# A change to a kernel

A Trainium2 kernel in Tile for eight cores. Each change is traced through the code before it is run; then its result is given, and at the end why.

## The inputs

From the reference program:

~~~python
D_MODEL = 1024
BATCH = 1
SEQ = 512
DEPTH = 1
MEM_LEN = 256
SSD_HEADS = 16
SSD_HEAD_DIM = 64
SSD_INNER = SSD_HEADS * SSD_HEAD_DIM
SSD_GROUPS = 2
SSD_HEADS_PER_GROUP = SSD_HEADS // SSD_GROUPS
SSD_STATE = 128
SSD_CONV = 4
SSD_CONV_DIM = SSD_INNER + 2 * SSD_GROUPS * SSD_STATE
SSD_CHUNK = 128
RET_HEADS = 8
RET_QK_DIM = 64
RET_V_DIM = 128
RET_QK = RET_HEADS * RET_QK_DIM
RET_INNER = RET_HEADS * RET_V_DIM
RET_CHUNK = 128
ROPE_BASE = 10000.0
MIX_WIDTH = SSD_INNER + RET_INNER
IN_SIZES = (SSD_INNER, SSD_CONV_DIM, SSD_HEADS, RET_QK, RET_QK, RET_INNER, RET_INNER)
IN_COLS = SSD_INNER + SSD_CONV_DIM + SSD_HEADS + 2 * RET_QK + 2 * RET_INNER
XATTN_HEADS = 4
XATTN_HEAD_DIM = D_MODEL // XATTN_HEADS
D_FF = 2752
FFN_CONV = 3
ALPHA = (2.0 * DEPTH) ** 0.25
BETA = (8.0 * DEPTH) ** -0.25
EPS = 1e-5
kernel_name = "hybrid_ssd_retention_deepnorm_layer"
_first_inputs = setup_float32
_narrow_inputs = setup_float32
~~~

The reference program's inputs, by name, type and shape, before any split over the cores:

~~~text
x: bfloat16 [1, 512, 1024]
mem: bfloat16 [1, 256, 1024]
w_in: bfloat16 [1, 1024, 5648]
ssd_conv_w: bfloat16 [1, 4, 1536]
ssd_conv_b: bfloat16 [1, 1536]
ssd_dt_bias: bfloat16 [1, 16]
ssd_a_log: bfloat16 [1, 16]
ssd_d: bfloat16 [1, 16]
ssd_norm_w: bfloat16 [1, 1024]
ret_gn_w: bfloat16 [1, 1024]
ret_gn_b: bfloat16 [1, 1024]
w_mix_out: bfloat16 [1, 2048, 1024]
ln1_g: bfloat16 [1, 1024]
ln1_b: bfloat16 [1, 1024]
w_xq: bfloat16 [1, 1024, 1024]
w_xk: bfloat16 [1, 1024, 1024]
w_xv: bfloat16 [1, 1024, 1024]
w_xo: bfloat16 [1, 1024, 1024]
ln2_g: bfloat16 [1, 1024]
ln2_b: bfloat16 [1, 1024]
w_ffn_up: bfloat16 [1, 1024, 5504]
b_ffn_up: bfloat16 [1, 5504]
ffn_conv_w: bfloat16 [1, 3, 5504]
ffn_conv_b: bfloat16 [1, 5504]
w_ffn_down: bfloat16 [1, 2752, 1024]
ln3_g: bfloat16 [1, 1024]
ln3_b: bfloat16 [1, 1024]
~~~

## The kernel

This version passes the check below. Parts that the changes do not touch are left out, as marked.

~~~python
import math
import numpy as np
import ml_dtypes
from concourse import mybir, bass
from concourse.libnrt import PhysicalAddress, get_dma_mask_from_physical, logical_to_physical_core_id
BF = mybir.dt.bfloat16
F32 = mybir.dt.float32
AF = mybir.ActivationFunctionType
OP = mybir.AluOpType
G = [list(range(8))]
ALPHA = 2.0 ** 0.25
EPS = 1e-5
ALLC = ("core_a", "core_b", "hbm")
PAIRC = ("core_a", "core_b")
SEGS = [(0, 115), (115, 115), (230, 114)]
WID = [512, 384, 256, 128]
def input_shard_spec():
    return {
        "mem": (None, "hbm", None),
        "w_xq": (None, None, PAIRC),
        "w_xk": (None, None, PAIRC),
        "w_xv": (None, None, PAIRC),
# ... lines 23 to 30 left out
def _tables():
# ... lines 32 to 34 left out
    cos = np.tile(np.cos(ang), (2, 1))
    sin = np.tile(np.sin(ang), (2, 1))
# ... lines 37 to 43 left out
    ident = np.eye(128)
    triu = np.triu(np.ones((128, 128)))
    rot = np.zeros((128, 128))
    for b in (0, 64):
        for i in range(32):
            rot[b + i + 32, b + i] = -1.0
            rot[b + i, b + i + 32] = 1.0
    cst = np.concatenate([ident, triu, rot, ident - 1.0 / 128], axis=1)
    p = np.arange(128)
    pair = (p[:, None] % 64 == p[None, :] % 64) / 1024.0
    sel = np.zeros((6, 2, 128))
# ... lines 55 to 57 left out
def kernel(tc, ins, outs):
    nc = tc.nc
    pe, act, dve, pool, sp = nc.tensor, nc.scalar, nc.vector, nc.gpsimd, nc.sync
    out = outs[0]
    pid = sp.partition_id()
    grp = (pid >> 2).with_bounds(min_val=0, max_val=1)
    tab_d, cst_d, pair_d, sel_d = [nc.inline_tensor(a, name=n) for a, n in zip(_tables(), ("rtab", "cmat", "pairmat", "selmat"))]
    W = {k: v[0] for k, v in ins.items()}
    with tc.sbuf_pool(name="sb", bufs=1) as sb, tc.psum_pool(name="ps", bufs=7) as pp, tc.psum_pool(name="pw", bufs=1) as pw:
        def S(name, shape, dt=BF, tag=None):
            return sb.tile(shape, dt, name=name, tag=tag or name)
        def P(shape, dt=F32):
            return pp.tile(shape, dt, name="ps", tag="ps")
        with tc.manual_schedule():
            x_t = S("x_t", [128, 4, 1024])
            cst = S("cst", [128, 512])
            w6 = {n: S("w_" + n, [128, 8, 128]) for n in ("xs", "B", "C", "qk", "z", "g")}
            wvdt = S("wvdt", [128, 8, 130])
            rows = S("rows", [16, 128])
            rowsb = S("rowsb", [16, 128])
# ... lines 78 to 82 left out
            wtile = pw.tile([128, 512], F32, name="warm")
            def warm(n):
                for _ in range(n):
                    pe.matmul(wtile[:], lhsT=cst[:, 0:128], rhs=xT[:, 0, :], start=True, stop=True)
            def win(dst, off, n):
                sp.dma_start(out=dst, in_=W["w_in"][:, bass.ds(off, n)].rearrange("(k p) c -> p k c", p=128))
            ppid = pool.partition_id()
            pgrp = (ppid >> 2).with_bounds(min_val=0, max_val=1)
            cw, cb = W["ssd_conv_w"], ins["ssd_conv_b"]
            offs = [ppid * 128, pgrp * 128 + 1024, pgrp * 128 + 1280]
            sp.dma_start(out=x_t[:, 0:2, :], in_=W["x"][0:256, :].rearrange("(t p) c -> p t c", p=128))
            act.dma_start(out=cst[:], in_=cst_d[:, :])
            act.dma_start(out=x_t[:, 2:4, :], in_=W["x"][256:512, :].rearrange("(t p) c -> p t c", p=128))
            act.preload_act_table_set("natural_log_exp_and_others")
            act.dma_start(out=dtb[:], in_=ins["ssd_dt_bias"][:, :].to_broadcast([128, 2]))
            selm = S("selm", [6, 2, 128])
            act.dma_start(out=selm[:], in_=sel_d[:, :, :])
            act.dma_start(out=alog[:], in_=ins["ssd_a_log"][:, :].to_broadcast([128, 2]))
            for i, o in enumerate(offs):
                pool.dma_start(out=rows[4 * i:4 * i + 4, :], in_=cw[:, bass.ds(o, 128)])
            for i, o in enumerate(offs):
                pool.dma_start(out=rows[12 + i:13 + i, :], in_=cb[:, bass.ds(o, 128)])
            win(wvdt[:, :, 128:130], pid * 2 + 2560, 2)
            win(wvdt[:, :, 0:128], pid * 128 + 3600, 128)
            win(w6["qk"][:, :, 0:64], pid * 64 + 2576, 64)
            win(w6["qk"][:, :, 64:128], pid * 64 + 3088, 64)
            win(w6["xs"][:], pid * 128 + 1024, 128)
            win(w6["B"][:], grp * 128 + 2048, 128)
            sp.dma_start(out=tabs[:], in_=tab_d[bass.ds(pid, 1), :, :, :].rearrange("o a p n -> p (o a) n"))
            win(w6["C"][:], grp * 128 + 2304, 128)
            win(w6["z"][:], pid * 128, 128)
            win(w6["g"][:], pid * 128 + 4624, 128)
            pool.dma_start(out=rowsb[8:9, :], in_=ins["ret_gn_w"][:, :])
            pool.dma_start(out=rowsb[9:10, :], in_=ins["ret_gn_b"][:, :])
            pool.dma_start(out=rowsb[10:11, :].rearrange("a (h p) -> a h p", h=2), in_=ins["ssd_d"][:, :].unsqueeze(2).to_broadcast([1, 2, 64]))
            pool.dma_start(out=rowsb[0:8, :], in_=W["ssd_norm_w"].rearrange("(r p) -> r p", p=128))
            pool.dma_start(out=pairm[:], in_=pair_d[:, :])
            for a in range(2):
                pool.dma_start(out=frow[5 * a:5 * a + 1, :], in_=ins["b_ffn_up"][:, bass.ds(ppid * 344 + 2752 * a, 344)])
                pool.dma_start(out=frow[5 * a + 1:5 * a + 4, :], in_=W["ffn_conv_w"][:, bass.ds(ppid * 344 + 2752 * a, 344)])
                pool.dma_start(out=frow[5 * a + 4:5 * a + 5, :], in_=ins["ffn_conv_b"][:, bass.ds(ppid * 344 + 2752 * a, 344)])
            mem_t = S("mem_t", [128, 1024])
            wk = S("wk", [128, 8, 256])
            wq = S("wq", [128, 8, 256])
            wv = S("wv", [128, 8, 256])
            sp.dma_start(out=mem_t[:], in_=W["mem"])
            for t, n in ((wk, "w_xk"), (wq, "w_xq"), (wv, "w_xv")):
                sp.dma_start(out=t[:], in_=W[n].rearrange("(k p) c -> p k c", p=128))
            wmix = S("wmix", [128, 16, 1024])
            for i in (2, 3, 0, 1):
                sp.dma_start(out=wmix[:, 4 * i:4 * i + 4, :], in_=W["w_mix_out"][512 * i:512 * i + 512, :].rearrange("(k p) c -> p k c", p=128))
            lnp = [S("lnp%d" % i, [128, 512], tag="lngate%d" % i if i in (2, 3) else None) for i in range(6)]
            def load_ln(i):
                n = ("ln1_g", "ln1_b", "ln2_g", "ln2_b", "ln3_g", "ln3_b")[i]
                for h in range(2):
                    sp.dma_start(out=lnp[i][64 * h:64 * h + 64, :], in_=ins[n][:, 512 * h:512 * h + 512].to_broadcast([64, 512]))
            ident, triu, rotm, cenm = (cst[:, 128 * i:128 * i + 128] for i in range(4))
            ones = S("ones", [128, 128])
            ones128 = S("ones128", [128, 128])
            onef = S("onef", [128, 1], F32)
            epsf = S("epsf", [128, 1], F32)
            pads = {n: S("pad" + n, [128, 515]) for n in ("xs", "B", "C")}
            dve.memset(ones[:], 1.0)
            dve.memset(ones128[:], 1.0 / 128)
            dve.memset(onef[:], 1.0)
# ... lines 148 to 164 left out
            dve.tensor_copy(xT[:, 4:6, :], xps[2][:])
            act.copy(xT[:, 6, :], xps[3][:, 0])
            dve.tensor_copy(xT[:, 7, :], xps[3][:, 1])
            vt = S("vt", [128, 4, 128])
            dtr = S("dtr", [128, 4, 2], F32)
            vps = []
            for t2 in range(2):
                ps = P([128, 2, 130])
                for tt in range(2):
                    t = 2 * t2 + tt
                    for k in range(8):
                        pe.matmul(ps[:, tt, :], lhsT=xT[:, k, 128 * t:128 * t + 128], rhs=wvdt[:, k, :], start=(k == 0), stop=(k == 7))
                dve.tensor_copy(dtr[:, 2 * t2:2 * t2 + 2, :], ps[:, :, 128:130])
                vps.append(ps)
            def projT(w):
                ps = P([128, 512])
                for k in range(8):
                    pe.matmul(ps[:], lhsT=w[:, k, :], rhs=xT[:, k, :], start=(k == 0), stop=(k == 7))
                return ps
# ... lines 184 to 193 left out
            for t2 in range(2):
                act.copy(vt[:, 2 * t2:2 * t2 + 2, :], vps[t2][:, :, 0:128])
            ps_qk = projT(w6["qk"])
            psr = P([128, 16], BF)
            pe.transpose(psr[:, 0:15], rows[0:15, :], ident[0:15, 0:15])
            prm = S("prm", [128, 16], F32)
            diag = S("diag", [128, 13, 128])
            dve.scalar_tensor_tensor(dt[:], dtr[:], 0.0, nab[:], OP.max, OP.add)
            dve.tensor_tensor(aneg[:], dt[:], ah[:].unsqueeze(1).to_broadcast([128, 4, 2]), OP.mult)
            dve.tensor_copy(ahi[:, 0], aneg[:])
            dve.tensor_tensor(ahi[:, 1], aneg[:], ahi[:, 0], OP.subtract)
            t12 = S("t12", [128, 2, 512])
            dve.tensor_tensor(t12[:, 0], ps_qk[:], tabs[:, 0], OP.mult)
            dve.tensor_tensor(t12[:, 1], ps_qk[:], tabs[:, 1], OP.mult)
            def conv_in(n, ps, eng):
                eng(pads[n][:, 3:515], ps[:])
            def diags(i):
                for q in range(4 * i, 4 * i + 4):
                    dve.tensor_scalar(diag[:, q, :], ident, prm[:, q:q + 1], None, OP.mult)
            def conv(i, n):
                ps2 = P([128, 512])
                for k in range(4):
                    pe.matmul(ps2[:], lhsT=diag[:, 4 * i + k, :], rhs=pads[n][:, k:k + 512], start=(k == 0), stop=(k == 3))
                return ps2
            def conv_out(i, n, ps2):
                o = S("o" + n, [128, 512])
                act.activation(o[:], ps2[:], AF.Silu, bias=prm[:, 12 + i:13 + i])
                return o
            conv_in("xs", projT(w6["xs"]), act.copy)
            psc = P([128, 4, 2])
            pe.matmul(psc[:], lhsT=triu, rhs=ahi[:, 0], start=True, stop=False)
            for i in range(2):
# ... lines 226 to 233 left out
            dve.tensor_tensor(acr[:], acsn[:], acp[:, :, 0], OP.subtract)
            dve.tensor_copy(acp[:, :, 1], acr[:])
            dve.tensor_tensor(acp[:, :, 2], acr[:], acp[:, :, 1], OP.subtract)
            dve.tensor_copy(prm[:, 0:15], psr[:, 0:15])
            pcv = {}
            def conv_pool(i, n):
                c = [S("pc%s%d" % (n, q), [128, 512], tag="pc%d" % q) for q in range(3)]
                for k in range(4):
                    pool.tensor_scalar(c[k % 2][:], pads[n][:, k:k + 512], prm[:, 4 * i + k:4 * i + k + 1], None, OP.mult)
                    if k:
                        pool.tensor_tensor(c[2][:], c[0][:] if k == 1 else c[2][:], c[k % 2][:], OP.add)
                return c[2]
            cv_xs = conv_pool(0, "xs")
            qk = S("qk", [64, 2, 512])
            for i in range(2):
                ps = P([128, 512])
                pe.matmul(ps[0:64, :], lhsT=ident[:, 64 * i:64 * i + 64], rhs=t12[:, 0], start=True, stop=False)
                pe.matmul(ps[0:64, :], lhsT=rotm[:, 64 * i:64 * i + 64], rhs=t12[:, 1], start=False, stop=True)
                act.copy(qk[:, i], ps[0:64, :])
            ps_B = projT(w6["B"])
            conv_in("B", ps_B, act.copy)
            pst = P([6, 512], BF)
            for j in range(4):
                pe.transpose(pst[:, 128 * j:128 * j + 128], acp[:, j].rearrange("p a h -> p (a h)"), ident)
            acrow = S("acrow", [6, 512])
            dve.tensor_copy(acrow[:], pst[:])
            offd = [512, 896, 1152]
            def cblocks(t):
                r = [(t[:, 128 * j:128 * j + 128], j, slice(128 * j, 128 * j + 128)) for j in range(4)]
                return r + [(t[:, offd[j]:offd[j] + 384 - 128 * j], j, slice(128 * j + 128, 512)) for j in range(3)]
            def causal(lhs, rhs, name, eng):
                dst = S(name, [128, 1280])
                for js, o0 in (((0, 1, 2, 3), 0), ((0,), 512), ((1, 2), 896)):
                    ps = P([128, 512])
                    o = 0
                    for j in js:
                        c0, n = (128 * j, 128) if o0 == 0 else (128 * j + 128, 384 - 128 * j)
                        pe.matmul(ps[:, o:o + n], lhsT=lhs[:, 128 * j:128 * j + 128], rhs=rhs[:, c0:c0 + n], start=True, stop=True, skip_group_check=True)
                        o += n
                    if o0 == 0:
                        dve.tensor_tensor(dst[:, 0:512].rearrange("p (j m) -> p j m", j=4), ps[:].rearrange("p (j m) -> p j m", j=4), triu.unsqueeze(1).to_broadcast([128, 4, 128]), OP.mult)
                    else:
                        eng(dst[:, o0:o0 + 384], ps[:, 0:384])
                return dst
            ST = causal(qk[:, 1], qk[:, 0], "ST", act.copy)
            E = S("E", [128, 2, 1280])
            dmx = S("dmx", [128, 2, 4, 128])
            for h in range(2):
# ... lines 282 to 285 left out
                for j in range(3):
                    act.activation(E[:, h, offd[j]:offd[j] + 384 - 128 * j], ps[:, 128 * j + 128:512], AF.Exp, bias=acsn[:, j, h:h + 1], scale=-1.0)
                act.activation(E[:, h, 0:512], dmx[:, h], AF.Exp, scale=-1.0)
            psr2 = P([128, 512])
            for i, (blk, j, cols) in enumerate(cblocks(ST[:])):
                pe.matmul(psr2[:, cols], lhsT=vt[:, j, :], rhs=blk, start=(i == 0), stop=True, skip_group_check=True)
            yrc = S("yrc", [128, 512])
            dve.tensor_copy(yrc[:], psr2[:])
            diags(1)
            ps_C = projT(w6["C"])
            psj = P([128, 512])
            pe.matmul(psj[:], lhsT=cenm, rhs=yrc[:], start=True, stop=True)
            sq = S("sq", [128, 512])
            act.activation(sq[:], psj[:], AF.Square)
            yrn = S("yrn", [128, 512])
            act.copy(yrn[:], psj[:])
            act.preload_act_table_set("silu_and_others")
            xs = conv_out(0, "xs", cv_xs)
            diags(2)
            conv_in("C", ps_C, dve.tensor_copy)
            bT = conv_out(1, "B", conv(1, "B"))
            psv = P([128, 4])
            for j in range(4):
                pe.matmul(psv[:, j:j + 1], lhsT=sq[:, 128 * j:128 * j + 128], rhs=ones128[:, 0:1], start=True, stop=True)
# ... lines 310 to 312 left out
            pool.tensor_tensor(rvs[:], rv[:], mhalf[:], OP.pow)
            psrb = P([128, 16], BF)
            pe.transpose(psrb[:, 0:11], rowsb[0:11, :], ident[0:11, 0:11])
            psf = P([128, 3, 10], BF)
            for i, (o, n) in enumerate(SEGS):
                pe.transpose(psf[0:n, i], frow[:, o:o + n], ident[0:10, 0:10])
            prb = S("prb", [128, 11], F32)
            dve.tensor_copy(prb[:], psrb[:, 0:11])
            dve.tensor_scalar(diag[:, 12, :], ident, prb[:, 10:11], None, OP.mult)
            cT = conv_out(2, "C", conv(2, "C"))
            ps_z = projT(w6["z"])
            psx = P([128, 4, 128], BF)
            for j in range(4):
                pe.transpose(psx[:, j], xs[:, 128 * j:128 * j + 128], ident)
            xdt = S("xdt", [128, 4, 2, 64])
            dve.tensor_tensor(xdt[:], psx[:].rearrange("p j (h d) -> p j h d", h=2), dt[:].unsqueeze(3).to_broadcast([128, 4, 2, 64]), OP.mult)
            GT = causal(bT, cT, "GT", act.copy)
            zs = S("zs", [128, 512])
            act.activation(zs[:], ps_z[:], AF.Silu)
            ps_g = projT(w6["g"])
            gs = S("gs", [128, 512])
            act.activation(gs[:], ps_g[:], AF.Silu)
            psb = P([128, 512])
            for j in range(4):
                pe.matmul(psb[:, 128 * j:128 * j + 128], lhsT=rvs[:, j:j + 1].to_broadcast([128, 128]), rhs=ident, start=True, stop=True)
            att = S("att", [128, 2, 1280])
            for h in range(2):
                dve.tensor_tensor(att[:, h], E[:, h], GT[:], OP.mult)
            yn = S("yn", [128, 512])
            dve.tensor_tensor(yn[:], yrn[:], psb[:], OP.mult)
            dve.tensor_scalar(yn[:], yn[:], prb[:, 8:9], prb[:, 9:10], OP.mult, OP.add)
            memT = S("memT", [128, 8, 128])
            ps_mem = P([128, 8, 128], BF)
            for k in range(8):
                pe.transpose(ps_mem[:, k], mem_t[:, 128 * k:128 * k + 128], ident)
            act.copy(memT[:], ps_mem[:])
            wqT = S("wqT", [128, 2, 1024])
            for d in range(2):
# ... lines 351 to 353 left out
                dve.tensor_copy(wqT[:, d], ps[:])
            def kv(w, n):
                ps = P([128, 2, 128])
                for d in range(2):
                    for k in range(8):
                        pe.matmul(ps[:, d], lhsT=w[:, k, 128 * d:128 * d + 128], rhs=memT[:, k, :], start=(k == 0), stop=(k == 7))
                o = S(n, [128, 2, 128])
                act.copy(o[:], ps[:])
                return o
            psy = P([128, 512])
            pe.matmul(psy[:], lhsT=diag[:, 12, :], rhs=xs[:], start=True, stop=True)
            blks = [cblocks(att[:, h]) for h in range(2)]
            for i in range(7):
                for h in range(2):
                    blk, j, cols = blks[h][i]
                    pe.matmul(psy[64 * h:64 * h + 64, cols], lhsT=xdt[:, j, h, :], rhs=blk, start=False, stop=True, skip_group_check=True)
            ysend = S("ysend", [128, 8, 2, 64])
            dve.tensor_tensor(ysend[:, :, 1, :], yn[:].rearrange("p (s f) -> p s f", s=8), gs[:].rearrange("p (s f) -> p s f", s=8), OP.mult)
            dve.tensor_tensor(ysend[:, :, 0, :], psy[:].rearrange("p (s f) -> p s f", s=8), zs[:].rearrange("p (s f) -> p s f", s=8), OP.mult)
            xres = S("xres", [128, 512], tag="GT")
            for h in range(2):
                sp.dma_start(out=xres[64 * h:64 * h + 64, :], in_=W["x"][bass.ds(pid * 64, 64), 512 * h:512 * h + 512])
            load_ln(0)
            load_ln(1)
            wo = S("wo", [128, 2, 1024], tag="att")
            sp.dma_start(out=wo[:], in_=W["w_xo"].rearrange("(k p) c -> p k c", p=128))
            fp = S("fp", [128, 3, 10], F32)
            for i, (o, n) in enumerate(SEGS):
                dve.tensor_copy(fp[0:n, i], psf[0:n, i])
            fb = S("fb", [128, 3, 2], F32)
            for i, (o, n) in enumerate(SEGS):
                for a in range(2):
                    dve.scalar_tensor_tensor(fb[0:n, i, a:a + 1], fp[0:n, i, 5 * a:5 * a + 1], fp[0:n, i, 5 * a + 3:5 * a + 4], fp[0:n, i, 5 * a + 4:5 * a + 5], OP.mult, OP.add)
            def bcast(dst, src, **pat):
                with tc.collective(replica_groups=G, shared_outs=[dst], sems=1) as cc:
                    (recv,) = cc.sems
                    inc = cc.remote_dma_broadcast_einops(dst, src, remote_sem=recv, **pat)
                    cc.wait_inc(recv, inc, acquire=[dst])
            yr = S("yr", [128, 8, 128])
            bcast(yr[:], ysend[:].rearrange("p s a f -> p s (a f)"), rearrange="R p S f -> S p R f")
            def wscale(ks):
                for k in ks:
                    dve.tensor_scalar(wmix[:, k, :], wmix[:, k, :], prb[:, k:k + 1], None, OP.mult)
# ... lines 397 to 413 left out
            def tokmm(lhs, rhs):
                ps = P([128, 512])
                n = len(lhs)
                for i in range(n):
                    for h in range(2):
                        pe.matmul(ps[64 * h:64 * h + 64, :], lhsT=lhs[i], rhs=rhs(i, h), start=(i == 0), stop=(i == n - 1), skip_group_check=True)
                return ps
            sqj = S("sqj", [128, 512], tag="sq")
            def stat(xp, sums, q):
                c = slice(256 * q, 256 * q + 256)
                act.activation(sqj[:, c], xp[:, c], AF.Square, accum_out=sums[:, q, 1:2])
# ... lines 425 to 445 left out
            def xpsum(pss, res, name, scal=ALPHA):
                xp = S(name + "xp", [128, 512], F32, tag="lnxp")
                sums = S(name + "sm", [128, 2, 2], F32)
                for q in range(2):
                    c = slice(256 * q, 256 * q + 256)
                    if name == "l1":
                        dve.scalar_tensor_tensor(xp[:, c], pss[:, c], scal, res[:, c], OP.mult, OP.add, accum_out=sums[:, q, 0:1])
                    else:
                        dve.scalar_tensor_tensor(xp[:, c], res[q][:], scal, pss[:, c], OP.mult, OP.add, accum_out=sums[:, q, 0:1])
                    stat(xp, sums, q)
                return xp, sums
            def halfT(src, q, dst):
                ps = P([128, 2, 2, 64], BF)
                for j in range(2):
                    c = 256 * q + 128 * j
                    pe.transpose(ps[:, j].rearrange("p h t -> p (h t)"), src[:, c:c + 128], ident)
                act.copy(dst, ps[:])
            KT = [(q, j, h) for q in range(2) for j in range(2) for h in range(2)]
            def kch(i):
                q, j, h = KT[i]
                return 4 * h + 2 * q + j
# ... lines 467 to 482 left out
            def nfill():
                for q in range(2):
                    ps = P([128, 512])
                    for d in range(2):
                        pe.matmul(ps[:], lhsT=vmT[:, d], rhs=wo[:, d, 512 * q:512 * q + 512], start=(d == 0), stop=(d == 1))
                    dve.tensor_copy(Nm[:, 512 * q:512 * q + 512], ps[:]) if q else act.copy(Nm[:, 0:512], ps[:])
            x1 = ln(xp1, sm1, 0, "l1", lambda o, q: halfT(o[q], 0, x1T[q][:]), nfill)
            def bcast2(dsts, srcs, **pat):
                with tc.collective(replica_groups=G, shared_outs=dsts, sems=2) as cc:
                    incs = [cc.remote_dma_broadcast_einops(dsts[q], srcs[q], remote_sem=cc.sems[q], **pat) for q in range(2)]
                    for q in range(2):
                        cc.wait_inc(cc.sems[q], incs[q], acquire=[dsts[q]])
            bcast2([Mall[:].rearrange("p r k m -> p r (k m)"), Nall[:]], [Mm[:].rearrange("p k m -> p (k m)"), Nm[:]], repeat="R p f -> S p R f")
            load_ln(2)
# ... lines 497 to 502 left out
            pss = tokmm([x1T[q][:, j, h, :] for q, j, h in KT], lambda i, h: Mall[:, 4 * h:4 * h + 4, kch(i), :])
            nmx = [S("nmx%d" % h, [128, 1], F32) for h in range(2)]
            sm = [S("sm%d" % h, [128, 1], F32) for h in range(2)]
            pr = [S("pr%d" % h, [128, 256], tag=("mem_t", "w_z")[h]) for h in range(2)]
            pT = [S("pT%d" % h, [128, 2, 2, 64], tag=("memT", "w_g")[h]) for h in range(2)]
            warm(6)
            for h in range(2):
# ... lines 510 to 530 left out
            def up(ps, i, a, q):
                o, n = SEGS[i]
                for kk in range(4):
                    k = 4 * q + kk
                    pe.matmul(ps[0:n, :], lhsT=wup[:, kch(k), a, o:o + n], rhs=xa[q][:, :, 64 * kk:64 * kk + 64], start=(k == 0), stop=(k == 7))
# ... lines 536 to 539 left out
            for i, (o, n) in enumerate(SEGS):
                hc = []
                for a in range(2):
# ... lines 543 to 548 left out
                    hh = hp[0:n, 2 * i + a]
                    f = lambda q: fp[0:n, i, 5 * a + q:5 * a + q + 1]
                    act.activation(hh[:, 2:514], ps[0:n, :], AF.Identity, bias=f(0))
                    c = S("hc%d%d" % (i, a), [115, 512], tag=("padB", "padC")[a])
                    act.activation(c[0:n], ps[0:n, :], AF.Identity, bias=fb[0:n, i, a:a + 1], scale=f(3))
                    dve.scalar_tensor_tensor(c[0:n], hh[:, 0:512], f(1), c[0:n], OP.mult, OP.add)
                    dve.scalar_tensor_tensor(c[0:n], hh[:, 1:513], f(2), c[0:n], OP.mult, OP.add)
                    hc.append(c)
                sa = S("sa%d" % i, [115, 512], tag=("oxs", "oB", "oC")[i])
                act.activation(sa[0:n], hc[0][0:n], AF.Silu)
                dve.tensor_tensor(actT[0:n, i], hc[1][0:n], sa[0:n], OP.mult)
            act.preload_act_table_set("natural_log_exp_and_others")
            dsend = [S("dsend%d" % q, [128, 8, 256], tag=("wv", "wo4")[q]) for q in range(2)]
            xall = S("xall", [128, 2, 8, 256], tag="Mall")
            pool.memset(xall[:], 0.0)
            def down(ps, q, s2, i):
                o, n = SEGS[i]
                for ss in range(2):
                    s = 2 * s2 + ss
                    for h in range(2):
                        c = 512 * h + 256 * q
                        pe.matmul(ps[64 * h:64 * h + 64, 256 * ss:256 * ss + 256], lhsT=actT[0:n, i, 64 * s:64 * s + 64], rhs=wdn[0:n, i, c:c + 256],
                                  start=(i == 0 and ss == 0), stop=True, skip_group_check=True)
# ... lines 572 to 607 left out
        NE = 8
        with tc.collective(replica_groups=G, shared_outs=[xall[:, q] for q in range(2)], sems=2) as cc:
# ... lines 610 to 624 left out
~~~

## The check

Each version is built for the chip and then run in the instruction-level simulator with its race detector on. The run must end, and the outputs must be finite and agree with the reference within bounds. A version can fail by a data race, a semaphore race, a deadlock, NaN or inf, wrong values, a read of memory that it has not written, or a refusal by the build. The simulator fills memory that was never written with NaN and refuses most reads of bytes that still belong to an earlier tile. Tile gives a tile its slot at its first write; tiles of one tag take their slots in the order in which the code first writes them, while other ready work may be reordered; a deadlock over slots is found when the kernel is built.

## Change 1, to the kernel above

~~~diff
--- before.py
+++ after.py
@@ -48,7 +48,7 @@
         for i in range(32):
             rot[b + i + 32, b + i] = -1.0
             rot[b + i, b + i + 32] = 1.0
-    cst = np.concatenate([ident, triu, rot, ident - 1.0 / 128], axis=1)
+    cst = np.concatenate([ident, triu, rot, ident - 1.0 / 128, np.tile(np.eye(64), (2, 1))], axis=1)
     p = np.arange(128)
     pair = (p[:, None] % 64 == p[None, :] % 64) / 1024.0
     sel = np.zeros((6, 2, 128))
@@ -70,8 +70,9 @@
             return pp.tile(shape, dt, name="ps", tag="ps")
         with tc.manual_schedule():
             x_t = S("x_t", [128, 4, 1024])
-            cst = S("cst", [128, 512])
-            w6 = {n: S("w_" + n, [128, 8, 128]) for n in ("xs", "B", "C", "qk", "z", "g")}
+            cst = S("cst", [128, 576])
+            w6 = {n: S("w_" + n, [128, 8, 128]) for n in ("xs", "qk", "z", "g")}
+            wbc = S("wbc", [128, 8, 64])
             wvdt = S("wvdt", [128, 8, 130])
             rows = S("rows", [16, 128])
             rowsb = S("rowsb", [16, 128])
@@ -88,60 +89,47 @@
                 sp.dma_start(out=dst, in_=W["w_in"][:, bass.ds(off, n)].rearrange("(k p) c -> p k c", p=128))
             ppid = pool.partition_id()
             pgrp = (ppid >> 2).with_bounds(min_val=0, max_val=1)
+            obc = (pgrp * 128 + ((ppid >> 1) & 1).with_bounds(min_val=0, max_val=1) * 256 + (ppid & 1).with_bounds(min_val=0, max_val=1) * 64) + 1024
             cw, cb = W["ssd_conv_w"], ins["ssd_conv_b"]
-            offs = [ppid * 128, pgrp * 128 + 1024, pgrp * 128 + 1280]
             sp.dma_start(out=x_t[:, 0:2, :], in_=W["x"][0:256, :].rearrange("(t p) c -> p t c", p=128))
             act.dma_start(out=cst[:], in_=cst_d[:, :])
             act.dma_start(out=x_t[:, 2:4, :], in_=W["x"][256:512, :].rearrange("(t p) c -> p t c", p=128))
-            act.preload_act_table_set("natural_log_exp_and_others")
+            act.preload_act_table_set("silu_and_others")
             act.dma_start(out=dtb[:], in_=ins["ssd_dt_bias"][:, :].to_broadcast([128, 2]))
             selm = S("selm", [6, 2, 128])
             act.dma_start(out=selm[:], in_=sel_d[:, :, :])
             act.dma_start(out=alog[:], in_=ins["ssd_a_log"][:, :].to_broadcast([128, 2]))
-            for i, o in enumerate(offs):
-                pool.dma_start(out=rows[4 * i:4 * i + 4, :], in_=cw[:, bass.ds(o, 128)])
-            for i, o in enumerate(offs):
-                pool.dma_start(out=rows[12 + i:13 + i, :], in_=cb[:, bass.ds(o, 128)])
+            for h in range(2):
+                pool.dma_start(out=rows[4:8, 64 * h:64 * h + 64], in_=cw[:, bass.ds(obc, 64)])
+            for h in range(2):
+                pool.dma_start(out=rows[9:10, 64 * h:64 * h + 64], in_=cb[:, bass.ds(obc, 64)])
+            pool.dma_start(out=rows[0:4, :], in_=cw[:, bass.ds(ppid * 128, 128)])
+            pool.dma_start(out=rows[8:9, :], in_=cb[:, bass.ds(ppid * 128, 128)])
+            win(wbc[:], (grp * 128 + ((pid >> 1) & 1).with_bounds(min_val=0, max_val=1) * 256 + (pid & 1).with_bounds(min_val=0, max_val=1) * 64) + 2048, 64)
             win(wvdt[:, :, 128:130], pid * 2 + 2560, 2)
             win(wvdt[:, :, 0:128], pid * 128 + 3600, 128)
             win(w6["qk"][:, :, 0:64], pid * 64 + 2576, 64)
             win(w6["qk"][:, :, 64:128], pid * 64 + 3088, 64)
             win(w6["xs"][:], pid * 128 + 1024, 128)
-            win(w6["B"][:], grp * 128 + 2048, 128)
             sp.dma_start(out=tabs[:], in_=tab_d[bass.ds(pid, 1), :, :, :].rearrange("o a p n -> p (o a) n"))
-            win(w6["C"][:], grp * 128 + 2304, 128)
             win(w6["z"][:], pid * 128, 128)
             win(w6["g"][:], pid * 128 + 4624, 128)
             pool.dma_start(out=rowsb[8:9, :], in_=ins["ret_gn_w"][:, :])
             pool.dma_start(out=rowsb[9:10, :], in_=ins["ret_gn_b"][:, :])
             pool.dma_start(out=rowsb[10:11, :].rearrange("a (h p) -> a h p", h=2), in_=ins["ssd_d"][:, :].unsqueeze(2).to_broadcast([1, 2, 64]))
             pool.dma_start(out=rowsb[0:8, :], in_=W["ssd_norm_w"].rearrange("(r p) -> r p", p=128))
-            pool.dma_start(out=pairm[:], in_=pair_d[:, :])
-            for a in range(2):
-                pool.dma_start(out=frow[5 * a:5 * a + 1, :], in_=ins["b_ffn_up"][:, bass.ds(ppid * 344 + 2752 * a, 344)])
-                pool.dma_start(out=frow[5 * a + 1:5 * a + 4, :], in_=W["ffn_conv_w"][:, bass.ds(ppid * 344 + 2752 * a, 344)])
-                pool.dma_start(out=frow[5 * a + 4:5 * a + 5, :], in_=ins["ffn_conv_b"][:, bass.ds(ppid * 344 + 2752 * a, 344)])
-            mem_t = S("mem_t", [128, 1024])
-            wk = S("wk", [128, 8, 256])
-            wq = S("wq", [128, 8, 256])
-            wv = S("wv", [128, 8, 256])
-            sp.dma_start(out=mem_t[:], in_=W["mem"])
-            for t, n in ((wk, "w_xk"), (wq, "w_xq"), (wv, "w_xv")):
-                sp.dma_start(out=t[:], in_=W[n].rearrange("(k p) c -> p k c", p=128))
-            wmix = S("wmix", [128, 16, 1024])
-            for i in (2, 3, 0, 1):
-                sp.dma_start(out=wmix[:, 4 * i:4 * i + 4, :], in_=W["w_mix_out"][512 * i:512 * i + 512, :].rearrange("(k p) c -> p k c", p=128))
             lnp = [S("lnp%d" % i, [128, 512], tag="lngate%d" % i if i in (2, 3) else None) for i in range(6)]
             def load_ln(i):
                 n = ("ln1_g", "ln1_b", "ln2_g", "ln2_b", "ln3_g", "ln3_b")[i]
                 for h in range(2):
                     sp.dma_start(out=lnp[i][64 * h:64 * h + 64, :], in_=ins[n][:, 512 * h:512 * h + 512].to_broadcast([64, 512]))
             ident, triu, rotm, cenm = (cst[:, 128 * i:128 * i + 128] for i in range(4))
+            fold = cst[:, 512:576]
             ones = S("ones", [128, 128])
             ones128 = S("ones128", [128, 128])
             onef = S("onef", [128, 1], F32)
             epsf = S("epsf", [128, 1], F32)
-            pads = {n: S("pad" + n, [128, 515]) for n in ("xs", "B", "C")}
+            pads = {n: S("pad" + n, [128, 515]) for n in ("xs", "bc")}
             dve.memset(ones[:], 1.0)
             dve.memset(ones128[:], 1.0 / 128)
             dve.memset(onef[:], 1.0)
@@ -165,10 +153,15 @@
             dve.tensor_copy(xT[:, 4:6, :], xps[2][:])
             act.copy(xT[:, 6, :], xps[3][:, 0])
             dve.tensor_copy(xT[:, 7, :], xps[3][:, 1])
+            psbc = P([128, 512])
+            for k in range(4):
+                for h in range(2):
+                    pe.matmul(psbc[64 * h:64 * h + 64, :], lhsT=wbc[:, 2 * k + h, :], rhs=xT[:, 2 * k + h, :], start=(k == 0), stop=(k == 3), skip_group_check=True)
+            dve.tensor_copy(pads["bc"][:, 3:515], psbc[:])
             vt = S("vt", [128, 4, 128])
             dtr = S("dtr", [128, 4, 2], F32)
             vps = []
-            for t2 in range(2):
+            def vdt(t2):
                 ps = P([128, 2, 130])
                 for tt in range(2):
                     t = 2 * t2 + tt
@@ -176,6 +169,44 @@
                         pe.matmul(ps[:, tt, :], lhsT=xT[:, k, 128 * t:128 * t + 128], rhs=wvdt[:, k, :], start=(k == 0), stop=(k == 7))
                 dve.tensor_copy(dtr[:, 2 * t2:2 * t2 + 2, :], ps[:, :, 128:130])
                 vps.append(ps)
+            vdt(0)
+            psr = P([128, 16], BF)
+            pe.transpose(psr[:, 0:10], rows[0:10, :], ident[0:10, 0:10])
+            prm = S("prm", [128, 16], F32)
+            dve.tensor_copy(prm[:, 0:10], psr[:, 0:10])
+            diag = S("diag", [128, 5, 128])
+            diagbc = S("diagbc", [128, 4, 64])
+            for q in range(4):
+                dve.tensor_scalar(diagbc[:, q, :], fold, prm[:, 4 + q:5 + q], None, OP.mult)
+            vdt(1)
+            psbo = P([64, 512])
+            for k in range(4):
+                pe.matmul(psbo[:], lhsT=diagbc[:, k, :], rhs=pads["bc"][:, k:k + 512], start=(k == 0), stop=(k == 3))
+            bcs = S("bcs", [64, 512])
+            act.activation(bcs[:], psbo[:], AF.Silu, bias=prm[0:64, 9:10])
+            act.preload_act_table_set("natural_log_exp_and_others")
+            mem_t = S("mem_t", [128, 1024], tag="padbc")
+            wk = S("wk", [128, 8, 256])
+            wq = S("wq", [128, 8, 256])
+            wv = S("wv", [128, 8, 256])
+            sp.dma_start(out=mem_t[:], in_=W["mem"])
+            for t, n in ((wk, "w_xk"), (wq, "w_xq"), (wv, "w_xv")):
+                sp.dma_start(out=t[:], in_=W[n].rearrange("(k p) c -> p k c", p=128))
+            wmix = S("wmix", [128, 16, 1024])
+            for i in (2, 3, 0, 1):
+                sp.dma_start(out=wmix[:, 4 * i:4 * i + 4, :], in_=W["w_mix_out"][512 * i:512 * i + 512, :].rearrange("(k p) c -> p k c", p=128))
+            bcall = S("bcall", [64, 8, 512], tag="Nall")
+            def bcast(dst, src, **pat):
+                with tc.collective(replica_groups=G, shared_outs=[dst], sems=1) as cc:
+                    (recv,) = cc.sems
+                    inc = cc.remote_dma_broadcast_einops(dst, src, remote_sem=recv, **pat)
+                    cc.wait_inc(recv, inc, acquire=[dst])
+            bcast(bcall[:], bcs[:], repeat="R p f -> S p R f")
+            pool.dma_start(out=pairm[:], in_=pair_d[:, :])
+            for a in range(2):
+                pool.dma_start(out=frow[5 * a:5 * a + 1, :], in_=ins["b_ffn_up"][:, bass.ds(ppid * 344 + 2752 * a, 344)])
+                pool.dma_start(out=frow[5 * a + 1:5 * a + 4, :], in_=W["ffn_conv_w"][:, bass.ds(ppid * 344 + 2752 * a, 344)])
+                pool.dma_start(out=frow[5 * a + 4:5 * a + 5, :], in_=ins["ffn_conv_b"][:, bass.ds(ppid * 344 + 2752 * a, 344)])
             def projT(w):
                 ps = P([128, 512])
                 for k in range(8):
@@ -194,32 +225,15 @@
             for t2 in range(2):
                 act.copy(vt[:, 2 * t2:2 * t2 + 2, :], vps[t2][:, :, 0:128])
             ps_qk = projT(w6["qk"])
-            psr = P([128, 16], BF)
-            pe.transpose(psr[:, 0:15], rows[0:15, :], ident[0:15, 0:15])
-            prm = S("prm", [128, 16], F32)
-            diag = S("diag", [128, 13, 128])
             dve.scalar_tensor_tensor(dt[:], dtr[:], 0.0, nab[:], OP.max, OP.add)
             dve.tensor_tensor(aneg[:], dt[:], ah[:].unsqueeze(1).to_broadcast([128, 4, 2]), OP.mult)
             dve.tensor_copy(ahi[:, 0], aneg[:])
             dve.tensor_tensor(ahi[:, 1], aneg[:], ahi[:, 0], OP.subtract)
             t12 = S("t12", [128, 2, 512])
-            dve.tensor_tensor(t12[:, 0], ps_qk[:], tabs[:, 0], OP.mult)
-            dve.tensor_tensor(t12[:, 1], ps_qk[:], tabs[:, 1], OP.mult)
-            def conv_in(n, ps, eng):
-                eng(pads[n][:, 3:515], ps[:])
-            def diags(i):
-                for q in range(4 * i, 4 * i + 4):
-                    dve.tensor_scalar(diag[:, q, :], ident, prm[:, q:q + 1], None, OP.mult)
-            def conv(i, n):
-                ps2 = P([128, 512])
-                for k in range(4):
-                    pe.matmul(ps2[:], lhsT=diag[:, 4 * i + k, :], rhs=pads[n][:, k:k + 512], start=(k == 0), stop=(k == 3))
-                return ps2
-            def conv_out(i, n, ps2):
-                o = S("o" + n, [128, 512])
-                act.activation(o[:], ps2[:], AF.Silu, bias=prm[:, 12 + i:13 + i])
-                return o
-            conv_in("xs", projT(w6["xs"]), act.copy)
+            for i in range(2):
+                dve.tensor_tensor(t12[:, i], ps_qk[:], tabs[:, i], OP.mult)
+            ps_xs = projT(w6["xs"])
+            act.copy(pads["xs"][:, 3:515], ps_xs[:])
             psc = P([128, 4, 2])
             pe.matmul(psc[:], lhsT=triu, rhs=ahi[:, 0], start=True, stop=False)
             for i in range(2):
@@ -234,24 +248,15 @@
             dve.tensor_tensor(acr[:], acsn[:], acp[:, :, 0], OP.subtract)
             dve.tensor_copy(acp[:, :, 1], acr[:])
             dve.tensor_tensor(acp[:, :, 2], acr[:], acp[:, :, 1], OP.subtract)
-            dve.tensor_copy(prm[:, 0:15], psr[:, 0:15])
-            pcv = {}
-            def conv_pool(i, n):
-                c = [S("pc%s%d" % (n, q), [128, 512], tag="pc%d" % q) for q in range(3)]
-                for k in range(4):
-                    pool.tensor_scalar(c[k % 2][:], pads[n][:, k:k + 512], prm[:, 4 * i + k:4 * i + k + 1], None, OP.mult)
-                    if k:
-                        pool.tensor_tensor(c[2][:], c[0][:] if k == 1 else c[2][:], c[k % 2][:], OP.add)
-                return c[2]
-            cv_xs = conv_pool(0, "xs")
+            for q in range(4):
+                dve.tensor_scalar(diag[:, q, :], ident, prm[:, q:q + 1], None, OP.mult)
             qk = S("qk", [64, 2, 512])
             for i in range(2):
                 ps = P([128, 512])
                 pe.matmul(ps[0:64, :], lhsT=ident[:, 64 * i:64 * i + 64], rhs=t12[:, 0], start=True, stop=False)
                 pe.matmul(ps[0:64, :], lhsT=rotm[:, 64 * i:64 * i + 64], rhs=t12[:, 1], start=False, stop=True)
                 act.copy(qk[:, i], ps[0:64, :])
-            ps_B = projT(w6["B"])
-            conv_in("B", ps_B, act.copy)
+            ps_z = projT(w6["z"])
             pst = P([6, 512], BF)
             for j in range(4):
                 pe.transpose(pst[:, 128 * j:128 * j + 128], acp[:, j].rearrange("p a h -> p (a h)"), ident)
@@ -268,14 +273,19 @@
                     o = 0
                     for j in js:
                         c0, n = (128 * j, 128) if o0 == 0 else (128 * j + 128, 384 - 128 * j)
-                        pe.matmul(ps[:, o:o + n], lhsT=lhs[:, 128 * j:128 * j + 128], rhs=rhs[:, c0:c0 + n], start=True, stop=True, skip_group_check=True)
+                        for q in range(len(lhs)):
+                            pe.matmul(ps[:, o:o + n], lhsT=lhs[q][:, 128 * j:128 * j + 128], rhs=rhs[q][:, c0:c0 + n], start=(q == 0), stop=(q == len(lhs) - 1), skip_group_check=True)
                         o += n
                     if o0 == 0:
                         dve.tensor_tensor(dst[:, 0:512].rearrange("p (j m) -> p j m", j=4), ps[:].rearrange("p (j m) -> p j m", j=4), triu.unsqueeze(1).to_broadcast([128, 4, 128]), OP.mult)
                     else:
                         eng(dst[:, o0:o0 + 384], ps[:, 0:384])
                 return dst
-            ST = causal(qk[:, 1], qk[:, 0], "ST", act.copy)
+            ST = causal([qk[:, 1]], [qk[:, 0]], "ST", act.copy)
+            dgrp = (dve.partition_id() >> 2).with_bounds(min_val=0, max_val=1)
+            bsel = S("bsel", [64, 4, 512], tag="pcb")
+            dve.tensor_copy(bsel[:], bcall[:, bass.ds(dgrp * 4, 4), :])
+            GT = causal([bsel[:, 0], bsel[:, 1]], [bsel[:, 2], bsel[:, 3]], "GT", act.copy)
             E = S("E", [128, 2, 1280])
             dmx = S("dmx", [128, 2, 4, 128])
             for h in range(2):
@@ -286,24 +296,29 @@
                 for j in range(3):
                     act.activation(E[:, h, offd[j]:offd[j] + 384 - 128 * j], ps[:, 128 * j + 128:512], AF.Exp, bias=acsn[:, j, h:h + 1], scale=-1.0)
                 act.activation(E[:, h, 0:512], dmx[:, h], AF.Exp, scale=-1.0)
+            ps_cx = P([128, 512])
+            for k in range(4):
+                pe.matmul(ps_cx[:], lhsT=diag[:, k, :], rhs=pads["xs"][:, k:k + 512], start=(k == 0), stop=(k == 3))
             psr2 = P([128, 512])
             for i, (blk, j, cols) in enumerate(cblocks(ST[:])):
                 pe.matmul(psr2[:, cols], lhsT=vt[:, j, :], rhs=blk, start=(i == 0), stop=True, skip_group_check=True)
             yrc = S("yrc", [128, 512])
             dve.tensor_copy(yrc[:], psr2[:])
-            diags(1)
-            ps_C = projT(w6["C"])
             psj = P([128, 512])
             pe.matmul(psj[:], lhsT=cenm, rhs=yrc[:], start=True, stop=True)
             sq = S("sq", [128, 512])
             act.activation(sq[:], psj[:], AF.Square)
+            act.preload_act_table_set("silu_and_others")
+            xs = S("oxs", [128, 512])
+            act.activation(xs[:], ps_cx[:], AF.Silu, bias=prm[:, 8:9])
+            zs = S("zs", [128, 512])
+            act.activation(zs[:], ps_z[:], AF.Silu)
+            att = S("att", [128, 2, 1280])
+            for h in range(2):
+                dve.tensor_tensor(att[:, h], E[:, h], GT[:], OP.mult)
             yrn = S("yrn", [128, 512])
-            act.copy(yrn[:], psj[:])
-            act.preload_act_table_set("silu_and_others")
-            xs = conv_out(0, "xs", cv_xs)
-            diags(2)
-            conv_in("C", ps_C, dve.tensor_copy)
-            bT = conv_out(1, "B", conv(1, "B"))
+            dve.tensor_copy(yrn[:], psj[:])
+            ps_g = projT(w6["g"])
             psv = P([128, 4])
             for j in range(4):
                 pe.matmul(psv[:, j:j + 1], lhsT=sq[:, 128 * j:128 * j + 128], rhs=ones128[:, 0:1], start=True, stop=True)
@@ -313,34 +328,39 @@
             pool.tensor_tensor(rvs[:], rv[:], mhalf[:], OP.pow)
             psrb = P([128, 16], BF)
             pe.transpose(psrb[:, 0:11], rowsb[0:11, :], ident[0:11, 0:11])
-            psf = P([128, 3, 10], BF)
-            for i, (o, n) in enumerate(SEGS):
-                pe.transpose(psf[0:n, i], frow[:, o:o + n], ident[0:10, 0:10])
             prb = S("prb", [128, 11], F32)
             dve.tensor_copy(prb[:], psrb[:, 0:11])
-            dve.tensor_scalar(diag[:, 12, :], ident, prb[:, 10:11], None, OP.mult)
-            cT = conv_out(2, "C", conv(2, "C"))
-            ps_z = projT(w6["z"])
+            dve.tensor_scalar(diag[:, 4, :], ident, prb[:, 10:11], None, OP.mult)
             psx = P([128, 4, 128], BF)
             for j in range(4):
                 pe.transpose(psx[:, j], xs[:, 128 * j:128 * j + 128], ident)
             xdt = S("xdt", [128, 4, 2, 64])
             dve.tensor_tensor(xdt[:], psx[:].rearrange("p j (h d) -> p j h d", h=2), dt[:].unsqueeze(3).to_broadcast([128, 4, 2, 64]), OP.mult)
-            GT = causal(bT, cT, "GT", act.copy)
-            zs = S("zs", [128, 512])
-            act.activation(zs[:], ps_z[:], AF.Silu)
-            ps_g = projT(w6["g"])
             gs = S("gs", [128, 512])
             act.activation(gs[:], ps_g[:], AF.Silu)
             psb = P([128, 512])
             for j in range(4):
                 pe.matmul(psb[:, 128 * j:128 * j + 128], lhsT=rvs[:, j:j + 1].to_broadcast([128, 128]), rhs=ident, start=True, stop=True)
-            att = S("att", [128, 2, 1280])
-            for h in range(2):
-                dve.tensor_tensor(att[:, h], E[:, h], GT[:], OP.mult)
             yn = S("yn", [128, 512])
             dve.tensor_tensor(yn[:], yrn[:], psb[:], OP.mult)
             dve.tensor_scalar(yn[:], yn[:], prb[:, 8:9], prb[:, 9:10], OP.mult, OP.add)
+            psy = P([128, 512])
+            pe.matmul(psy[:], lhsT=diag[:, 4, :], rhs=xs[:], start=True, stop=True)
+            blks = [cblocks(att[:, h]) for h in range(2)]
+            for i in range(7):
+                for h in range(2):
+                    blk, j, cols = blks[h][i]
+                    pe.matmul(psy[64 * h:64 * h + 64, cols], lhsT=xdt[:, j, h, :], rhs=blk, start=False, stop=True, skip_group_check=True)
+            ysend = S("ysend", [128, 8, 2, 64])
+            dve.tensor_tensor(ysend[:, :, 1, :], yn[:].rearrange("p (s f) -> p s f", s=8), gs[:].rearrange("p (s f) -> p s f", s=8), OP.mult)
+            dve.tensor_tensor(ysend[:, :, 0, :], psy[:].rearrange("p (s f) -> p s f", s=8), zs[:].rearrange("p (s f) -> p s f", s=8), OP.mult)
+            xres = S("xres", [128, 512], tag="GT")
+            for h in range(2):
+                sp.dma_start(out=xres[64 * h:64 * h + 64, :], in_=W["x"][bass.ds(pid * 64, 64), 512 * h:512 * h + 512])
+            load_ln(0)
+            load_ln(1)
+            wo = S("wo", [128, 2, 1024], tag="att")
+            sp.dma_start(out=wo[:], in_=W["w_xo"].rearrange("(k p) c -> p k c", p=128))
             memT = S("memT", [128, 8, 128])
             ps_mem = P([128, 8, 128], BF)
             for k in range(8):
@@ -360,23 +380,9 @@
                 o = S(n, [128, 2, 128])
                 act.copy(o[:], ps[:])
                 return o
-            psy = P([128, 512])
-            pe.matmul(psy[:], lhsT=diag[:, 12, :], rhs=xs[:], start=True, stop=True)
-            blks = [cblocks(att[:, h]) for h in range(2)]
-            for i in range(7):
-                for h in range(2):
-                    blk, j, cols = blks[h][i]
-                    pe.matmul(psy[64 * h:64 * h + 64, cols], lhsT=xdt[:, j, h, :], rhs=blk, start=False, stop=True, skip_group_check=True)
-            ysend = S("ysend", [128, 8, 2, 64])
-            dve.tensor_tensor(ysend[:, :, 1, :], yn[:].rearrange("p (s f) -> p s f", s=8), gs[:].rearrange("p (s f) -> p s f", s=8), OP.mult)
-            dve.tensor_tensor(ysend[:, :, 0, :], psy[:].rearrange("p (s f) -> p s f", s=8), zs[:].rearrange("p (s f) -> p s f", s=8), OP.mult)
-            xres = S("xres", [128, 512], tag="GT")
-            for h in range(2):
-                sp.dma_start(out=xres[64 * h:64 * h + 64, :], in_=W["x"][bass.ds(pid * 64, 64), 512 * h:512 * h + 512])
-            load_ln(0)
-            load_ln(1)
-            wo = S("wo", [128, 2, 1024], tag="att")
-            sp.dma_start(out=wo[:], in_=W["w_xo"].rearrange("(k p) c -> p k c", p=128))
+            psf = P([128, 3, 10], BF)
+            for i, (o, n) in enumerate(SEGS):
+                pe.transpose(psf[0:n, i], frow[:, o:o + n], ident[0:10, 0:10])
             fp = S("fp", [128, 3, 10], F32)
             for i, (o, n) in enumerate(SEGS):
                 dve.tensor_copy(fp[0:n, i], psf[0:n, i])
@@ -384,11 +390,6 @@
             for i, (o, n) in enumerate(SEGS):
                 for a in range(2):
                     dve.scalar_tensor_tensor(fb[0:n, i, a:a + 1], fp[0:n, i, 5 * a:5 * a + 1], fp[0:n, i, 5 * a + 3:5 * a + 4], fp[0:n, i, 5 * a + 4:5 * a + 5], OP.mult, OP.add)
-            def bcast(dst, src, **pat):
-                with tc.collective(replica_groups=G, shared_outs=[dst], sems=1) as cc:
-                    (recv,) = cc.sems
-                    inc = cc.remote_dma_broadcast_einops(dst, src, remote_sem=recv, **pat)
-                    cc.wait_inc(recv, inc, acquire=[dst])
             yr = S("yr", [128, 8, 128])
             bcast(yr[:], ysend[:].rearrange("p s a f -> p s (a f)"), rearrange="R p S f -> S p R f")
             def wscale(ks):
@@ -503,7 +504,7 @@
             pss = tokmm([x1T[q][:, j, h, :] for q, j, h in KT], lambda i, h: Mall[:, 4 * h:4 * h + 4, kch(i), :])
             nmx = [S("nmx%d" % h, [128, 1], F32) for h in range(2)]
             sm = [S("sm%d" % h, [128, 1], F32) for h in range(2)]
-            pr = [S("pr%d" % h, [128, 256], tag=("mem_t", "w_z")[h]) for h in range(2)]
+            pr = [S("pr%d" % h, [128, 256], tag=("padbc", "w_z")[h]) for h in range(2)]
             pT = [S("pT%d" % h, [128, 2, 2, 64], tag=("memT", "w_g")[h]) for h in range(2)]
             warm(6)
             for h in range(2):
@@ -549,12 +550,12 @@
                     hh = hp[0:n, 2 * i + a]
                     f = lambda q: fp[0:n, i, 5 * a + q:5 * a + q + 1]
                     act.activation(hh[:, 2:514], ps[0:n, :], AF.Identity, bias=f(0))
-                    c = S("hc%d%d" % (i, a), [115, 512], tag=("padB", "padC")[a])
+                    c = S("hc%d%d" % (i, a), [115, 512], tag=("padxs", "padbc")[a])
                     act.activation(c[0:n], ps[0:n, :], AF.Identity, bias=fb[0:n, i, a:a + 1], scale=f(3))
                     dve.scalar_tensor_tensor(c[0:n], hh[:, 0:512], f(1), c[0:n], OP.mult, OP.add)
                     dve.scalar_tensor_tensor(c[0:n], hh[:, 1:513], f(2), c[0:n], OP.mult, OP.add)
                     hc.append(c)
-                sa = S("sa%d" % i, [115, 512], tag=("oxs", "oB", "oC")[i])
+                sa = S("sa%d" % i, [115, 512], tag=("oxs", "zs", "gs")[i])
                 act.activation(sa[0:n], hc[0][0:n], AF.Silu)
                 dve.tensor_tensor(actT[0:n, i], hc[1][0:n], sa[0:n], OP.mult)
             act.preload_act_table_set("natural_log_exp_and_others")
~~~

### Trace

1. The hunks, in order.
 - `cst` gains a fifth block, `np.tile(np.eye(64), (2, 1))`, making 576 columns, viewed as `fold`.
 - `w6` loses B and C, and `wbc` [128, 8, 64] arrives.
 - `obc` and a matching SP expression choose 64 columns per core; the filled rows of `rows` shrink to 10.
 - The first ACT table preload becomes silu. The mem, wk, wq, wv, wmix, pairm and frow loads move later.
 - `pads` becomes xs and bc.
 - New: `psbc`, `vdt`, early `psr`/`prm`, `diagbc`, `psbo`, `bcs`, and `mem_t` under tag padbc.
 - `bcall` (tag Nall) is filled by a first `bcast`.
 - The Pool convolution of xs goes; `ps_cx` does it on PE.
 - `causal` takes lists; `bsel` (tag pcb) feeds an earlier GT.
 - ps_z, ps_g, zs, att, psy, ysend, xres, wo and psf change place; `yrn` moves to DVE; diag index 12 becomes 4.
 - pr0, hc and sa take other tags.

2. Column choice. `obc` is 1024 + 128·(pid>>2) + 256·((pid>>1)&1) + 64·(pid&1). Core 0 gives 1024, core 1 gives 1088, core 2 gives 1280, core 3 gives 1344. Core 5 gives 1216, and core 7 gives 1472, ending at 1536 = `SSD_CONV_DIM`. The removed offsets were 1024 and 1280 plus 128·group, so core order within a group is B low, B high, C low, C high. The `w_in` version starts at 2048 where B's weights stood and 2304 for C; core 7 ends at 2560, where dt begins. Both agree.

3. `rows` and `prm`. Rows 0:4 are the xs taps, 4:8 the bc taps written twice (h = 0, 1), 8 the xs bias, 9 the bc bias twice. The transpose reads `rows[0:10, :]`, all written. So `prm[:, 4 + q]` holds tap q in both halves, `prm[0:64, 9:10]` the bc bias and `prm[:, 8:9]` the xs bias. Every use matches.

4. `psbc`. For k = 0 the loop writes partitions 0:64 with chunk 0 and 64:128 with chunk 1, both start=True. k = 1 uses chunks 2 and 3; k = 3 ends with 6 and 7. Does the second start erase the first group's bits? The Trainium skill (PSUM) states that the clear covers the bank on the quadrants written, here 0–1 and then 2–3, so the groups are independent. Even chunks sum below, odd ones above.

5. The convolution. `diagbc[p, q, m]` is 1 where p mod 64 = m, times tap q. Contracting 128 partitions gives (even part + odd part)·tap for 64 channels, which is the projection's convolution. The parts are rounded to bf16 before they are summed, where the earlier code rounded the sum; that adds error of bf16 size only. Columns 0:3 of `pads["bc"]` must be zero. That memset lies in left-out lines 148–164, which the diff leaves unchanged; the old dictionary's names B and C would have to be reached by iteration there. It is not settled by a printed line.

6. Slot padbc. `pads["bc"]` is last read by the psbo matmuls; `mem_t` is first written by an SP DMA after them. SP waits there. What do those matmuls need? x_t, cst, wbc, rows: all issued on SP, ACT or Pool before that point. SP holds tabs, w_z and w_g ahead of it too, so nothing circular forms. Later `pr0` follows the ps_mem transposes and `hc01` follows pr0. padxs goes to hc00 after ps_cx; oxs, zs and gs go to sa after psx/psy and ysend. All are in write order.

7. The first broadcast. Source `bcs` [64, 512], destination `bcall` [64, 8, 512], pattern "R p f -> S p R f", which has the same ranks as the Mall use ([128, 1024] to [128, 8, 1024]). The semaphore is the collective's own, waited by `cc.wait_inc(recv, inc, acquire=[dst])`. Its input needs only ACT's Silu, so every core reaches it without waiting on a peer. Pool's pairm and frow loads come after; frow is read by psf much later, so no wait turns back.

8. Slot Nall. Can a peer write Nall while a core still reads `bcall`? The read is the DVE copy into `bsel`, before ysend. Nall is a shared output of a later collective, declared in `shared_outs=dsts`, and its ready signals follow the release of the old tile. The yr exchange lies between as well: a peer cannot finish it before this core's ysend, whose att depends on GT and hence on bsel. The slot is therefore free by data flow alone. If Nall's left-out declaration carries another tag, the slots are simply distinct.

9. `bsel`. `bass.ds(dgrp * 4, 4)` is 0:4 or 4:8, inside 8, on the free dimension, with partitions 0:64 from dim 0. It is a legal one-input copy from SBUF to SBUF. The register expression on DVE is new. SP and Pool make the same kind for DMA, and the Trainium skill describes VectorE operands at register-held offsets in PSUM, which shows the form exists. The `& 1` operator on such expressions is also new, with no printed precedent.

10. `causal`. For GT, len(lhs) = 2. Block j = 0 runs q = 0 with start=True, then q = 1 accumulating; block j = 1's start clears the bank's bits, but block 0 is complete and data is kept. The last pair, js = (1, 2), goes to offsets 0:256 and 256:384. For ST, len 1 reproduces the old flags. B low × C low plus B high × C high is the 128-long product. Operands both start at partition 0.

11. PSUM slots, 7. Suspicion: `ps_z` now lives across many allocations. From ps_z to zs come pst, three ST, three GT, two head tiles, ps_cx, psr2 and psj. If slots rotated strictly, the third GT tile would wait for ps_z. They come from a free pool, however; the passing kernel kept psf live across cT, ps_z, psx, three GT tiles, ps_g, psb and ps_mem, more than 7. Counting live tiles: ps_z, ps_cx, psr2, psj is 4, and after Silu ps_g, psv, psrb, psx stay below 7. vps0 and vps1 with psr, psbo, psbc make 5. No cycle.

12. `yrn` on DVE reads psj while ACT's Square reads the same bank. The Trainium skill (PSUM) counts even read against read as a collision. The two touch one tile, and Tile serialises same-bank pairs of two engines, so they are ordered.

13. Tables. Silu first, then natural_log_exp before the softplus part (left out, after projT), then silu before xs. Square and copy sit between. An Exp in lines 148–164 would fall under silu; the Trainium skill says a load is normally placed before each activation that needs one, so this costs time at most.

14. Space. Removed: w_B and w_C 4096, pc 3072, oB/oC 2048, padB/padC 2060, diag 2048, mem_t's own 2048 bytes. Added: wbc 1024, padbc about 2048, diagbc 512, bcs 1024, bsel 4096, cst 128, and bcall 8192 only if Nall is not a shared tag. That is smaller, or about 1.6 KiB larger. Left-out tiles using dropped tags could keep their bytes; the total cannot be formed.

15. Moved reads. wo (tag att) is loaded after the psy matmuls that read att; xres (tag GT) after the att products; `diag[:, 4, :]` is written from prb before psy; diag 0:4 is written before ps_cx. The xs pad is written by `act.copy(pads["xs"][:, 3:515], ps_xs[:])` before use. Names conv_pool, pcv and conv_in have no printed later use.

16. Weighing. No printed line breaks order, value or shape. The riskiest new access is DVE's dynamic read of `bcall`, closed by `cc.wait_inc(recv, inc, acquire=[dst])` and the order of cores in step 2. What remains is builder acceptance of the new register expressions, space, and left-out names. The forecast is a pass.

Verdict before the run: it passes the check (chance of passing: 77 in 100).

### Result

The version passed the check.

## Why change 1 passed

A near version deadlocked:

~~~text
concourse.bass_interp.DeadlockException: Deadlock detected!
Tile padbc_175 (needed by I-183, InstMemset from kernel.py::149) is waiting for a slot of tag 'padbc' (without tag= or offset=, a tile's tag is its name) of pool 'sb' (bufs=1); all of that tag's slots are held by mem_t_151.
If the tiles on a line above must be live at the same time, raise bufs= for their tag or give some of them another tag.
Core 0, ins I-254, InstTensorCopy from kernel.py::160 deadlocked waiting for instruction I-183, InstMemset from kernel.py::149 to start in instruction I-254
[cut]
~~~

From that version to this one (the hunks that bear on the fault; 9 others are left out):

~~~diff
--- before.py
+++ after.py
@@ -118,14 +119,4 @@
             pool.dma_start(out=rowsb[10:11, :].rearrange("a (h p) -> a h p", h=2), in_=ins["ssd_d"][:, :].unsqueeze(2).to_broadcast([1, 2, 64]))
             pool.dma_start(out=rowsb[0:8, :], in_=W["ssd_norm_w"].rearrange("(r p) -> r p", p=128))
-            mem_t = S("mem_t", [128, 1024], tag="padbc")
-            wk = S("wk", [128, 8, 256])
-            wq = S("wq", [128, 8, 256])
-            wv = S("wv", [128, 8, 256])
-            sp.dma_start(out=mem_t[:], in_=W["mem"])
-            for t, n in ((wk, "w_xk"), (wq, "w_xq"), (wv, "w_xv")):
-                sp.dma_start(out=t[:], in_=W[n].rearrange("(k p) c -> p k c", p=128))
-            wmix = S("wmix", [128, 16, 1024])
-            for i in (2, 3, 0, 1):
-                sp.dma_start(out=wmix[:, 4 * i:4 * i + 4, :], in_=W["w_mix_out"][512 * i:512 * i + 512, :].rearrange("(k p) c -> p k c", p=128))
             lnp = [S("lnp%d" % i, [128, 512], tag="lngate%d" % i if i in (2, 3) else None) for i in range(6)]
             def load_ln(i):
@@ -194,4 +186,14 @@
             act.activation(bcs[:], psbo[:], AF.Silu, bias=prm[0:64, 9:10])
             act.preload_act_table_set("natural_log_exp_and_others")
+            mem_t = S("mem_t", [128, 1024], tag="padbc")
+            wk = S("wk", [128, 8, 256])
+            wq = S("wq", [128, 8, 256])
+            wv = S("wv", [128, 8, 256])
+            sp.dma_start(out=mem_t[:], in_=W["mem"])
+            for t, n in ((wk, "w_xk"), (wq, "w_xq"), (wv, "w_xv")):
+                sp.dma_start(out=t[:], in_=W[n].rearrange("(k p) c -> p k c", p=128))
+            wmix = S("wmix", [128, 16, 1024])
+            for i in (2, 3, 0, 1):
+                sp.dma_start(out=wmix[:, 4 * i:4 * i + 4, :], in_=W["w_mix_out"][512 * i:512 * i + 512, :].rearrange("(k p) c -> p k c", p=128))
             bcall = S("bcall", [64, 8, 512], tag="Nall")
             def bcast(dst, src, **pat):
~~~

The place most easily broken is tag `padbc`, shared in pool `sb` (bufs=1) by `pads["bc"]`, `mem_t`, `pr0` and later the `hc` tiles of a = 1. The rule, from the stated check and the message: a tile takes its slot at its first write, in code order, and a later tile of the tag waits for release.

In this version the pad is first written by its memset, filled by `dve.tensor_copy(pads["bc"][:, 3:515], psbc[:])`, and last read by the `psbo` matmuls. Only then comes `sp.dma_start(out=mem_t[:], in_=W["mem"])`. SP may wait there, but what those matmuls load (`x_t`, `cst`, `wbc`, `rows`) is issued earlier on SP or on other queues, so the pad drains.

The near version issued the `mem_t` DMA before the memset. `mem_t` then held the only slot until its last reader, the `ps_mem` transposes far below. The message says so: `padbc_175`, needed by I-183 (InstMemset), waits while the slot is held by `mem_t_151`, and I-254 (InstTensorCopy) waits for I-183. In the code printed here `psbo` and `ps_mem` share tag `ps`, whose tiles are first written in code order. `psbo` comes first and its matmuls read the pad, so the transposes could not run before the pad was written, which closes the cycle. Moving the `mem_t` block below `psbo` removes it. The build found that cycle, so no program existed.

On a chip. No chip run of this version is shown, and a pass in the simulator leaves that open.

The trace in hindsight. The forecast was right. Step 6 decided it, with the true cause: pad first, `mem_t` after `psbo`.

Step 7, "waited by `cc.wait_inc`": false; by default that call executes nothing. The `bsel` copy, reading the acquired `bcall`, waits for the count of 16.

Step 8, "free by data flow alone": not shown. Printed `nfill` builds `Nm` from `vmT` and `wo`, not from `yr`; any link lies in left-out lines. Its remark on ready signals also rests on no printed line.

Steps 5, 13 and 14 leaned on left-out lines. The message names a memset waiting for the `padbc` tile, which answers step 5's doubt that one exists. The pass settles, for the build and simulator, `& 1`, the dynamic DVE read and space.

To carry over. When a change puts a later-loaded tile under an earlier tile's single-slot tag, check that its first write comes in code after the earlier tile's last read, and that nothing the earlier tile's readers need is queued behind that write.
